# A change to a kernel

A Trainium2 kernel in raw Bass. Each change is traced through the code before it is run; then its result is given, and at the end why.

## The inputs

From the reference program:

~~~python
D_MODEL = 1024
BATCH = 1
SEQ = 256
DEPTH = 2
CHUNK = 64
N_MIXERS = 2
DA_HEADS = 8
DA_HEAD_DIM = 64
DA_V_DIM = 2 * DA_HEAD_DIM
DA_PROJ = 3 * DA_HEADS * 2 * DA_HEAD_DIM
Q_BLOCK = 128
GLA_HEADS = 4
GLA_KEY_WIDTH = D_MODEL // 2
GLA_VAL_WIDTH = D_MODEL
GLA_DK = GLA_KEY_WIDTH // GLA_HEADS
GLA_DV = GLA_VAL_WIDTH // GLA_HEADS
GLA_PROJ = 2 * GLA_KEY_WIDTH + 2 * GLA_VAL_WIDTH
GLA_GATE_RANK = 16
GLA_TAU = 16.0
FFN_DIM = 2816
N_EXPERTS = 8
TOP_K = 2
EXPERT_DIM = 3584
EXPERT_BLOCK = 256
NORM_EPS = 1e-6
kernel_name = "hybrid_diffattn_gla_moe_adaln_encoder"
_drawn_inputs = setup_inputs
def setup_inputs(seed: int = 0) -> dict:
    key = jax.random.key(seed)
    ks = iter(jax.random.split(key, 40))
    n_a = (DEPTH + 1) // 2
    n_b = DEPTH // 2
    D = D_MODEL
    def nrm(shape, scale):
        return jax.random.normal(next(ks), shape, jnp.float32) * scale
    def gain(shape):
        return 1.0 + nrm(shape, 0.05)
    return {
        "x": nrm((BATCH, SEQ, D), 1.0),
        "c": nrm((BATCH, D), 1.0),
        "ada_w": nrm((DEPTH, D, 6 * D), D ** -0.5),
        "ada_b": nrm((DEPTH, 6 * D), 0.02),
        "norm1_g": gain((DEPTH, D)),
        "norm2_g": gain((DEPTH, D)),
        "da_w_in": nrm((n_a, D, DA_PROJ), D ** -0.5),
        "da_q_gain": gain((n_a, 2, DA_HEAD_DIM)),
        "da_k_gain": gain((n_a, 2, DA_HEAD_DIM)),
        "da_lam_q1": nrm((n_a, DA_HEAD_DIM), 0.1),
        "da_lam_k1": nrm((n_a, DA_HEAD_DIM), 0.1),
        "da_lam_q2": nrm((n_a, DA_HEAD_DIM), 0.1),
        "da_lam_k2": nrm((n_a, DA_HEAD_DIM), 0.1),
        "da_subln_g": gain((n_a, DA_V_DIM)),
        "da_w_out": nrm((n_a, DA_HEADS * DA_V_DIM, D), (DA_HEADS * DA_V_DIM) ** -0.5),
        "gla_w_in": nrm((n_b, D, GLA_PROJ), D ** -0.5),
        "gla_w_a1": nrm((n_b, D, GLA_GATE_RANK), D ** -0.5),
        "gla_w_a2": nrm((n_b, GLA_GATE_RANK, GLA_KEY_WIDTH), GLA_GATE_RANK ** -0.5),
        "gla_b_a": nrm((n_b, GLA_KEY_WIDTH), 0.1),
        "gla_out_g": gain((n_b, GLA_DV)),
        "gla_w_out": nrm((n_b, GLA_VAL_WIDTH, D), GLA_VAL_WIDTH ** -0.5),
        "ffn_w1": nrm((n_a, D, FFN_DIM), D ** -0.5),
        "ffn_w3": nrm((n_a, D, FFN_DIM), D ** -0.5),
        "ffn_w2": nrm((n_a, FFN_DIM, D), FFN_DIM ** -0.5),
        "moe_router": nrm((n_b, D, N_EXPERTS), D ** -0.5),
        "moe_w1": nrm((n_b, N_EXPERTS, D, EXPERT_DIM), D ** -0.5),
        "moe_w3": nrm((n_b, N_EXPERTS, D, EXPERT_DIM), D ** -0.5),
        "moe_w2": nrm((n_b, N_EXPERTS, EXPERT_DIM, D), EXPERT_DIM ** -0.5),
    }
def setup_inputs(seed=0):
    import zlib
    import numpy as np
    out = dict(_drawn_inputs(seed))
    spreads = {}
    factors = {'da_k_gain': 3.006, 'da_lam_q1': 6.995, 'da_lam_k1': 8.0}
    for name, (base, spread) in spreads.items():
        noise = np.random.default_rng([zlib.crc32(name.encode()), seed]).standard_normal(out[name].shape)
        drawn = base * np.exp(spread * noise) if base else spread * noise
        out[name] = __import__('jax').numpy.asarray(drawn.astype(out[name].dtype))
    for name, factor in factors.items():
        out[name] = (out[name] * factor).astype(out[name].dtype)
    return out
~~~

## The kernel

This version passes the check below. Parts that the changes do not touch are left out, as marked.

~~~python
import math
from contextlib import ExitStack
import concourse.bass as bass
from concourse import mybir
ALU = mybir.AluOpType
ACT = mybir.ActivationFunctionType
AX_X = mybir.AxisListType.X
F32 = mybir.dt.float32
F32R = mybir.dt.float32r
I32 = mybir.dt.int32
P = 128
D = 1024
S = 256
TT = S // P
KT = D // P
# ... lines 16 to 27 left out
NE = 8
EF = 3584
FW = 512
# ... lines 31 to 37 left out
SLOT = KT * FW
SUB = 1024
PPC = SLOT // SUB
PIECES = 5
# ... lines 42 to 49 stand in the diff
    for f in range(NCH):
        order += [("w1", f), next(ada), ("w3", f), next(ada)]
        if f:
            order += [("w2", f - 1)]
    order += [("w2", NCH - 1)]
# ... lines 55 to 61 left out
def stream_of_expert():
    order = []
# ... lines 64 to 68 left out
def build(nc, t):
    order = stream_before_experts()
    index = {key: i for i, key in enumerate(order)}
# ... lines 72 to 83 left out
    FQ = len(fpieces)
# ... lines 85 to 88 left out
    SPREAD_AT = 5
    PT_AT = g_last["w3", 0] + 5
# ... lines 91 to 97 stand in the diff
            return ctx.enter_context(nc.sbuf_tensor(name, shape, dt))
        def sem(name):
            return ctx.enter_context(nc.semaphore(name))
        with ExitStack() as of_mixers:
            def sb_mixer(name, shape):
                return of_mixers.enter_context(nc.sbuf_tensor(name, shape, F32))
# ... lines 104 to 107 left out
            hT = sb_mixer("hT", [P, KT, S])
            halves = sb_mixer("halves", [P, P])
            dist = sb_mixer("dist", [P, S])
# ... lines 111 to 119 left out
        ident = sb("ident", [P, P])
        ones = sb("ones", [P, P])
        tri = sb("tri", [P, P])
        slot_no = sb("slot_no", [P, P])
        NPAR = 8 + 16 + 16 + 96 + 5
        par = sb("par", [P, NPAR])
# ... lines 126 to 132 stand in the diff
        eps = sb("eps", [P, 4])
        gq = sb("gq", [P, 8])
        rstd = sb("rstd", [P, KT, S])
        work = sb("work", [P, 2, 2048])
        small = sb("small", [P, 2, 16])
# ... lines 138 to 141 left out
        posx = sb("posx", [P, 2, TT, NE])
        rt = sb("rt", [P, 9, TT * NE])
        Pm = sb("Pm", [P, TT, P], F32R)
        PmT = sb("PmT", [P, S], F32R)
        with ExitStack() as of_trunk:
            xT = of_trunk.enter_context(nc.sbuf_tensor("xT", [P, KT, S], F32))
            sq = of_trunk.enter_context(nc.sbuf_tensor("sq", [P, KT, S], F32))
# ... lines 149 to 157 stand in the diff
        s_const = sem("s_const")
        s_constv = sem("s_constv")
        s_tp = sem("s_tp")
        s_par = sem("s_par")
        s_cact = sem("s_cact")
# ... lines 163 to 168 stand in the diff
        s_root = sem("s_root")
        s_hp = sem("s_hp")
        s_h = sem("s_h")
        s_fill = sem("s_fill")
        s_evac = sem("s_evac")
# ... lines 174 to 209 left out
        s_st = sem("s_st")
        s_go = sem("s_go")
# ... lines 212 to 217 stand in the diff
        s_ht = sem("s_ht")
        s_hth = sem("s_hth")
        s_htl = sem("s_htl")
# ... lines 221 to 224 left out
        s_lgm = sem("s_lgm")
        s_rexp = sem("s_rexp")
# ... lines 227 to 229 left out
        w_free = sem("w_free")
# ... lines 231 to 247 left out
        s_xt2 = sem("s_xt2")
        s_xa = sem("s_xa")
# ... lines 250 to 255 left out
        s_achain = sem("s_achain")
        s_gchain = sem("s_gchain")
# ... lines 258 to 264 stand in the diff
        wa2 = work[0:GLA_RANK, 1, 1536:2048]
        x_rows = work[:, :, 0:D]
        def att(h):
            w = work[:, h % 2, :]
# ... lines 269 to 286 left out
        x_acc = rstd[:, :, :].rearrange("p (t k) s -> p t (k s)", t=TT)
# ... lines 288 to 291 left out
        before, lower_e = work[:, 1, 0:P], work[:, 1, P:P + NE * NE].rearrange("p (e o) -> p e o", e=NE)
# ... lines 293 to 295 left out
        cmp_a = ada_acc[:, 0, 0:128].rearrange("p (t e o) -> p t e o", t=TT, e=NE)
        cmp_b = ada_acc[:, 0, 128:256].rearrange("p (t e o) -> p t e o", t=TT, e=NE)
# ... lines 298 to 303 left out
        def source(key):
            kind, i = key
# ... lines 306 to 319 left out
        def slot_view(i, k, n):
            return ring[:, i % SLOTS, 0:k * n].rearrange("p (k n) -> p k n", k=k)
        def expert_source(e, i):
            what, c, part = eorder[i]
            own = slice(e, e + 1) if isinstance(e, int) else bass.ds(e, 1)
# ... lines 325 to 333 left out
        def raw_tile(q):
            kind, f, j = fpieces[q]
# ... lines 336 to 348 left out
        def wait_landed(eng, i):
            eng.wait_ge(landed[i % SLOTS], 16 * (i // SLOTS + 1))
        block = ctx.enter_context(nc.Block())
        @block.sync
        def _(sp):
            sp.dma_start(x_rows, t["x"][0].rearrange("(t p) d -> p t d", p=P)).then_inc(s_small, 16)
            for r, name in ((88, "da_q_gain"), (89, "da_k_gain")):
                sp.dma_start(row_a[r:r + 1, :], t[name].rearrange("o m d -> o (m d)")).then_inc(s_small, 16)
            sp.dma_start(row_a[90:91, :], t["da_subln_g"]).then_inc(s_small, 16)
            sp.dma_start(row_a[91:93, :], t["gla_out_g"].rearrange("o (k p) -> (o k) p", p=P)).then_inc(s_small, 16)
            for j, name in enumerate(("da_lam_q1", "da_lam_k1", "da_lam_q2", "da_lam_k2")):
# ... lines 360 to 366 stand in the diff
                else:
                    sp.wait_ge(s_fill, 2 * proj_rank[key])
            def load(i, key):
                if i >= SLOTS:
                    wait_used(order[i - SLOTS])
                src, k, n = source(key)
                sp.dma_start(slot_view(i, k, n), src).then_inc(landed[i % SLOTS], 16)
            for i, key in enumerate(order):
                load(i, key)
                if key == ("w1", 1):
                    sp.wait_ge(s_o, H)
# ... lines 378 to 384 stand in the diff
                    if at - SLOTS < PRE:
                        wait_used(order[at - SLOTS])
                    else:
                        sp.wait_ge(slot_left, at - SLOTS - PRE + 1)
                    src, k, n = expert_source(m, i)
                    sp.dma_start(slot_view(at, k, n), src).then_inc(landed[at % SLOTS], 16)
            sp.wait_ge(s_fin, 1)
            for tt in range(TT):
                sp.dma_start(t["out"][0, tt * P:(tt + 1) * P, :], x_acc[:, tt, :]).then_inc(s_out, 16)
            sp.wait_ge(s_out, 16 * TT)
        @block.gpsimd
        def _(pool):
            n = [0]
            def link(ins):
                n[0] += 1
                ins.then_inc(s_gchain, 1)
                pool.wait_ge(s_gchain, n[0])
            nc.gpsimd.memset(ident[:], 0.0).then_inc(s_gchain, 1)
            nc.gpsimd.memset(ones[:], 1.0).then_inc(s_gchain, 1)
# ... lines 404 to 412 left out
            link(nc.gpsimd.iota(dist_i, pattern=[[-1, S]], base=P, channel_multiplier=1))
            link(nc.gpsimd.iota(slot_i, pattern=[[1, S]], base=0, channel_multiplier=0))
# ... lines 415 to 420 stand in the diff
                                    pattern=[[1, P]], channel_multiplier=-1)
            nc.gpsimd.affine_select(out=lower_e, in_=lower_e, compare_op=ALU.is_gt, fill=0.0, base=0,
                                    pattern=[[1, NE], [-1, NE]], channel_multiplier=0).then_inc(s_tables, 1)
            pool.wait_ge(s_xa, 4)
            for m in range(1, NE):
                for n in range(4):
                    tt, half = divmod(n, 2)
                    dst = x_acc[:, tt, half * 512:(half + 1) * 512]
                    pool.wait_ge(s_scb, 4 * (m - 1) + n + 1)
                    nc.gpsimd.tensor_tensor(dst, dst, scattered[:, n % 2, :], ALU.add).then_inc(s_add, 1)
        @block.tensor
        def _(pe):
            mm = nc.tensor.matmul
# ... lines 434 to 437 left out
            nc.tensor.transpose(psum[7][:, 128:176], row_b[0:48, :], ident[0:48, 0:48]).then_inc(s_tp, 1)
            for b in range(4):
                for j in range(2):
                    for i in range(TT):
                        last = nc.tensor.transpose(psum[b][:, j * S + i * P:j * S + (i + 1) * P],
                                                   x_rows[:, i, (2 * b + j) * P:(2 * b + j + 1) * P], ident[:])
# ... lines 444 to 455 stand in the diff
                    pe.wait_ge(s_sq, 8 * n + k + 1)
                    last = mm(psum[6][:, 0:S], ones[:], sq[:, k, :], start=(k == 0), stop=(k == KT - 1))
                if k == KT - 1:
                    last.then_inc(s_ssq, 1)
            def half_project(key, ready, token_major, g):
# ... lines 461 to 465 left out
                if f >= 4:
                    pe.wait_ge(s_evac, f - 3)
# ... lines 468 to 481 left out
            def project(key, ready, token_major):
                for g in range(2):
                    half_project(key, ready, token_major, g)
            def qk_sums(f):
                pe.wait_ge(s_qsq, f + 1)
                if f >= 2:
# ... lines 488 to 498 stand in the diff
                    qk_sums(2 * (i - 1))
                    qk_sums(2 * (i - 1) + 1)
                if i in (2, 4):
                    turn_third(0, 1 + i // 2)
            turn_third(0, 4)
# ... lines 504 to 512 left out
            def turn_map(h):
# ... lines 514 to 519 left out
                nc.tensor.transpose(psum[4][:, 2 * P:3 * P], a["d1"][:, P:S], ident[:]).then_inc(s_pt, 1)
# ... lines 521 to 528 left out
            def head_sums(g):
                pe.wait_ge(s_oe, 2 * g + 2)
                mm(psum[SUB_BANKS[g]][:, :], ones[:], sq[:, 2 * g:2 * g + 2, :], start=True, stop=True).then_inc(s_oss, 1)
            pe.wait_ge(s_qn, 8)
            pe.wait_ge(s_evac, 12)
# ... lines 534 to 552 left out
            def hidden(what, f, j):
# ... lines 554 to 560 left out
                for k in range(KT):
                    if g == 0:
                        pe.wait_ge(s_h, 8 + k + 1)
# ... lines 564 to 567 left out
                last.then_inc(w_free, 1)
            def ffn_out(f):
                n = ffn_width(f) // P
                for j in range(n):
# ... lines 572 to 587 left out
                    last.then_inc(w_free, 1)
            for f in range(NCH):
# ... lines 590 to 592 left out
                if f:
                    ffn_out(f - 1)
# ... lines 595 to 601 stand in the diff
            last.then_inc(s_a1, 1)
            h2 = (hT, s_h, 16)
            project(("in1", 0), h2, False)
            turn_third(1, 4)
# ... lines 606 to 671 left out
            pe.wait_ge(s_evac, 24)
# ... lines 673 to 690 left out
            project(("out1", 0), (oT, s_gn, 0), False)
            half_project(("out1", 1), (oT, s_gn, 0), False, 0)
# ... lines 693 to 728 stand in the diff
                            for tt in range(TT):
                                last = mm(psum[bank][:, k * P:(k + 1) * P], h[:, tt, own], Pm[:, tt, :],
                                          start=(tt == 0), stop=(tt == TT - 1))
                    last.then_inc(s_gt, 1)
            def spread(m):
                pe.wait_ge(s_eye, m)
                for n in range(4):
                    tt, half = divmod(n, 2)
                    to, own = PmT[:, tt * P:(tt + 1) * P], slice(half * 512, (half + 1) * 512)
                    mm(psum[2 + n][:, :], to, hg_1[0][:, (m - 1) % 2, own], start=True, stop=False)
                    mm(psum[2 + n][:, :], to, hg_1[1][:, (m - 1) % 2, own], start=False, stop=True).then_inc(s_sct, 1)
# ... lines 740 to 747 left out
            def expert(m):
                for q in range(EQ):
# ... lines 750 to 792 left out
                    last.then_inc(w_free, 1)
# ... lines 794 to 808 left out
                    if q == GAIN_AT and m == 0:
                        pe.wait_ge(s_dg, 1)
                        for k in range(KT):
                            last = mm(psum[6 + k // 4][:, (k % 4) * P:(k % 4 + 1) * P], ones[:], diag[:, k, :],
                                      start=True, stop=True)
                        last.then_inc(s_g2, 1)
                    if q == GATHER_AT and m + 1 < NE + OVER:
                        gather(m + 1)
# ... lines 817 to 823 stand in the diff
            pe.wait_ge(s_ovf, 1)
            more = [pe.value_load(ovi[0:1, o:o + 1], min_val=1, max_val=2) for o in range(OVER)]
# ... lines 826 to 832 left out
        def _(act):
            A = nc.scalar.activation
            n_link = [0]
            def link(ins):
                n_link[0] += 1
                ins.then_inc(s_achain, 1)
                act.wait_ge(s_achain, n_link[0])
# ... lines 840 to 843 left out
            rows(row_a, 24, t["norm2_g"].rearrange("l (k p) -> (l k) p", p=P), 16)
            rows(row_a, 40, t["ada_b"][0:1].rearrange("l (k p) -> (l k) p", p=P), 48)
# ... lines 846 to 851 stand in the diff
                if n == 0:
                    act.wait_ge(s_constv, 1)
                for k in range(KT):
                    act.wait_ge(s_x, 8 * n + k + 1)
                    A(sq[:, k, :], xT[:, k, :], ACT.Square).then_inc(s_sq, 1)
            tiles_done = [0]
            def split_up_to(q_end):
                while tiles_done[0] <= min(q_end, FQ - 1):
                    q = tiles_done[0]
                    kind, f, j = fpieces[q]
                    wait_landed(act, index[kind, f])
                    act.wait_ge(w_free, q + 1)
                    A(split_tile(w_hi, q), raw_tile(q), ACT.Copy).then_inc(hi_done, 1)
                    tiles_done[0] += 1
# ... lines 866 to 872 stand in the diff
                        A(hg_hi[:, k, :], sq[:, k, :], ACT.Identity, bias=mod[:, l, c + k:c + k + 1]).then_inc(s_nr, 1)
                    else:
                        A(hT[:, k, :], hT[:, k, :], ACT.Identity, bias=mod[:, l, c + k:c + k + 1]).then_inc(s_h, 1)
            def evac(f, dst, func=ACT.Copy):
                act.wait_ge(s_fill, f + 1)
                A(dst, psum[f % 4][:, :], func).then_inc(s_evac, 1)
            def root(dst, src, kind):
                A(dst, src, ACT.Sqrt, bias=eps[:, kind:kind + 1]).then_inc(s_root, 1)
            def load_sqrt_table():
# ... lines 882 to 888 stand in the diff
                    act.wait_ge(s_qn, f - 1)
                root(rstd[:, 2 * (f % 2) + 2:2 * (f % 2) + 4, :], psum[4 + f % 2][:, :], 1)
            for b in range(4):
                act.wait_ge(s_xt, b + 1)
                A(xT[:, 2 * b:2 * b + 2, :], psum[b][:, :], ACT.Copy).then_inc(s_x, 2)
# ... lines 894 to 899 stand in the diff
                if f < 4:
# ... lines 901 to 903 left out
                A(sq[:, 2 * (f % 4):2 * (f % 4) + 2, :], psum[f % 4][:, :], ACT.Square).then_inc(s_qsq, 1)
# ... lines 905 to 922 left out
            def head_rstd():
                for g in range(4):
                    act.wait_ge(s_oss, g + 1)
                    A(rstd[:, 2 * g:2 * g + 2, :], psum[SUB_BANKS[g]][:, :], ACT.Ln, bias=eps[:, 2:3]).then_inc(s_achain, 1)
                n_link[0] += 4
                act.wait_ge(s_achain, n_link[0])
                for g in range(4):
                    A(rstd[:, 2 * g:2 * g + 2, :], rstd[:, 2 * g:2 * g + 2, :], ACT.Exp, scale=-0.5).then_inc(s_root, 1)
            def head_out(h):
# ... lines 932 to 935 left out
                A(oT[:, h, :], psum[5][:, 0:S], ACT.Copy).then_inc(s_oe, 1)
# ... lines 937 to 979 left out
            A(dd[:, :, :], dd[:, :, :], ACT.Exp).then_inc(s_ed, 1)
# ... lines 981 to 984 left out
            A(kdt[:, 4:8, :], psum[5][:, :], ACT.Copy).then_inc(s_kde, 1)
# ... lines 986 to 989 left out
            def take_head(g):
                act.wait_ge(s_go, g + 1)
                A(rstd[:, 2 * g:2 * g + 2, :], psum[6 + g % 2][:, :], ACT.Square)
                A(oT[:, 2 * g:2 * g + 2, :], psum[6 + g % 2][:, :], ACT.Copy).then_inc(s_goe, 1)
# ... lines 994 to 1011 left out
            def split_to(Q_end, m_end):
                while tiles_done[0] <= min(Q_end, piece_no(m_end, EQ - 1)):
# ... lines 1014 to 1017 left out
                    act.wait_ge(w_free, Q + 1)
                    A(w_hi[:, Q % PIECES, :], raw_piece(m, q), ACT.Copy).then_inc(hi_done, 1)
                    tiles_done[0] += 1
            act.wait_ge(s_gn, 8)
# ... lines 1022 to 1038 stand in the diff
                for g in range(2):
                    last = A(hg_1[0][:, m % 2, g * 512:(g + 1) * 512], psum[g][:, :], ACT.Copy)
                last.then_inc(s_gh, 1)
            def take_spread(m, n):
# ... lines 1043 to 1045 left out
                A(scattered[:, n % 2, :], psum[2 + n][:, :], ACT.Copy).then_inc(s_scb, 1)
            def high_out(m):
                act.wait_ge(s_yt, m + 1)
                act.wait_ge(s_gge, m + 1)
                for half in range(2):
                    own = slice(half * 512, (half + 1) * 512)
                    last = A(hg_1[0][:, m % 2, own], y_raw[:, own], ACT.Copy, scale=gcol[:, 0:1])
                last.then_inc(s_yh, 1)
            def load_over(e, m, i):
# ... lines 1055 to 1057 left out
                act.dma_start(slot_view(at, k, n), src).then_inc(landed[at % SLOTS], 16)
            def expert(m, over=None):
# ... lines 1060 to 1064 left out
                for q in range(EQ):
# ... lines 1066 to 1072 left out
                    if q == g_first["w3", c] and what == "w3":
                        act.wait_ge(w_free, PIECES + piece_no(m, q))
# ... lines 1075 to 1085 left out
                    if q == PT_AT + 1:
                        act.wait_ge(s_gg, m + 1)
                        A(PmT[:, :], psum[7][:, 0:S], ACT.Copy)
                        A(gcol[:, :], psum[7][:, S:S + 1], ACT.Copy).then_inc(s_gge, 1)
# ... lines 1090 to 1120 left out
        def _(dve):
            v = nc.vector
            n_link = [0]
            def link(ins):
                n_link[0] += 1
# ... lines 1126 to 1131 stand in the diff
            v.tensor_scalar(gq[:, 0:1], par[:, QG:QG + 1], 1.0, None, ALU.mult)
            v.tensor_scalar(gq[:, 1:2], par[:, QG + 1:QG + 2], math.sqrt(DH), None, ALU.mult)
            v.tensor_scalar(gq[:, 2:3], par[:, QG + 2:QG + 3], (1.0 - LAMBDA_INIT) * math.sqrt(P), None, ALU.mult)
            link(v.tensor_scalar(gq[:, 3:5], par[:, QG + 3:QG + 5], math.sqrt(DV), None, ALU.mult))
# ... lines 1136 to 1141 stand in the diff
            link(v.memset(dist[0:64, 192:256], HIDDEN))
            dve.wait_ge(s_small, 16 * 14)
            v.tensor_tensor(lam_pr[:, 0, :], lam_in[:, 0, :], lam_in[:, 1, :], ALU.mult)
            link(v.tensor_tensor(lam_pr[:, 1, :], lam_in[:, 2, :], lam_in[:, 3, :], ALU.mult))
            v.tensor_reduce(lam[:, 0:2], lam_pr, AX_X, ALU.add).then_inc(s_lam, 1)
            dve.wait_ge(s_lam, 1)
            dve.sem_inc(s_constv, 1)
            dve.wait_ge(s_lame, 1)
# ... lines 1150 to 1164 stand in the diff
                            dve.wait_ge(s_modp, n - 1)
                        v.tensor_scalar(acc, w[:, 0, :], c_act[:, 0:1], None, ALU.mult).then_inc(s_ada, 1)
                    else:
                        dve.wait_ge(s_ada, chunk * (KT - 1) + k)
                        step = v.scalar_tensor_tensor(acc, w[:, k, :], c_act[:, k:k + 1], acc, ALU.mult, ALU.add)
                        if k == KT - 1:
                            step.then_inc(ada_used, 1)
                        else:
                            step.then_inc(s_ada, 1)
                    ada_done[0] += 1
            def mod_third(l, third):
                dve.wait_ge(s_modp, 6 * l + third + 1)
                m = mod[:, l, 8 * third:8 * third + 8]
                for half in range(2):
                    last = v.tensor_reduce(m[:, 4 * half:4 * half + 4],
                                           psum[6 + half][:, :].rearrange("p (j c) -> p j c", j=4), AX_X, ALU.add)
                link(last)
                v.tensor_tensor(m, m, par[:, AB + 48 * l + 8 * third:AB + 48 * l + 8 * third + 8],
# ... lines 1183 to 1198 stand in the diff
                    dve.wait_ge(w_free, PIECES + FQ)
# ... lines 1200 to 1213 stand in the diff
                dve.wait_ge(s_evac, f + 1)
                dst = (bufA if f < 4 else bufB)[:, 2 * (f % 4):2 * (f % 4) + 2, :]
                r = rstd[:, 2 * (f % 2) + 2:2 * (f % 2) + 4, :]
                link(v.reciprocal(r, r))
# ... lines 1218 to 1224 left out
            def biased(h):
# ... lines 1226 to 1238 left out
                v.tensor_reduce(nm[:, 2:4], a["t0"], AX_X, ALU.max, negate=True).then_inc(s_mx, 1)
            def differ(h):
# ... lines 1241 to 1251 left out
                v.scalar_tensor_tensor(a["d0"], a["t0"][:, 1, :], nm[:, 13:14], a["d0"], ALU.mult,
                                       ALU.add).then_inc(s_pd, 1)
# ... lines 1254 to 1276 left out
            def residual(l, f0):
                dve.wait_ge(s_mod, 6 * l + 3)
                for g in range(4):
                    f = f0 + g
                    dve.wait_ge(s_fill, f + 1)
                    for j in range(2):
# ... lines 1283 to 1285 left out
                        if j == 0:
                            last.then_inc(s_x, 1)
                    last.then_inc(s_evac, 1)
                    dve.wait_ge(s_evac, f + 1)
                    dve.sem_inc(s_x, 1)
# ... lines 1291 to 1295 left out
            for k in range(KT):
                dve.wait_ge(s_nr, k + 1)
                v.scalar_tensor_tensor(hg_lo[:, k, :], sq[:, k, :], mod[:, 0, 24 + k:25 + k],
                                       hg_hi[:, k, :].bitcast(F32), ALU.add, ALU.subtract).then_inc(s_h, 1)
            for q, (what, f, j) in enumerate(fpieces):
                split_up_to(q + AHEAD)
                if what == "w3":
# ... lines 1303 to 1309 left out
                    v.tensor_tensor(hid_lo[:, f % 2, j // 2, o:o + S], prod_f[:, g % 4, :],
                                    hid_hi[:, f % 2, j // 2, o:o + S].bitcast(F32), ALU.subtract).then_inc(s_hidl, 1)
# ... lines 1312 to 1315 left out
            for m in range(KT):
                if m < 6:
                    dve.wait_ge(s_y, m // 2 + 1)
                else:
                    dve.wait_ge(w_free, PIECES + FQ)
                v.scalar_tensor_tensor(xT[:, m, :], psum[m // 2][:, (m % 2) * S:(m % 2 + 1) * S],
                                       mod[:, 0, 40 + m:41 + m], xT[:, m, :], ALU.mult, ALU.add).then_inc(s_x, 1)
            gains(2)
            invert_root(2)
# ... lines 1325 to 1331 stand in the diff
                v.scalar_tensor_tensor(le[:, tt, :], lz[:, tt, :], -1.0, lz[:, tt, :], ALU.mult, ALU.max).then_inc(s_zb, 1)
            dve.wait_ge(s_ln, 1)
            v.scalar_tensor_tensor(la, lz, 0.0, le, ALU.min, ALU.subtract).then_inc(s_la, 1)
            ada_steps(KT)
# ... lines 1336 to 1338 left out
            v.tensor_tensor(d16, b16[:, :, CHUNK - 1:CHUNK].to_broadcast([P, GH * NC, CHUNK]), b16,
                            ALU.subtract).then_inc(s_dd, 1)
            dve.wait_ge(s_evac, 20)
# ... lines 1342 to 1366 left out
            for g in range(GH):
# ... lines 1368 to 1372 left out
                dve.wait_ge(s_evac, 25 + g)
# ... lines 1374 to 1381 left out
            r3 = [rt[:, j, :].rearrange("p (t e) -> p t e", t=TT) for j in range(9)]
            sel, tmp, ex, lg = r3[0], r3[3], r3[4], r3[5]
# ... lines 1384 to 1419 stand in the diff
                for tt in range(TT):
                    last = v.tensor_scalar(Pm[:, tt, :], slot_no[:], posx[:, int(m >= NE), tt, own], None, ALU.is_equal)
                last.then_inc(s_P, 1)
            def gates_of(e):
# ... lines 1424 to 1429 stand in the diff
                link(v.tensor_scalar(gate[:, tt, :], ex[:, tt, :], mx[:, 4 + tt:5 + tt], None, ALU.mult))
            gates_of(0)
# ... lines 1432 to 1435 left out
            def overflow_table():
# ... lines 1437 to 1448 left out
                v.tensor_copy(ovi[:, :], rt[:, 5, 0:2 * OVER]).then_inc(s_ovf, 1)
            def split_to(Q_end, m_end):
                while tiles_done[0] <= min(Q_end, piece_no(m_end, EQ - 1)):
# ... lines 1452 to 1454 left out
                    v.tensor_tensor(w_lo[:, Q % PIECES, :], raw_piece(m, q), w_hi[:, Q % PIECES, :].bitcast(F32),
                                    ALU.subtract).then_inc(lo_done, 1)
# ... lines 1457 to 1462 left out
            def raw_out(m):
                dve.wait_ge(w_free, PIECES + piece_no(m, EQ))
                for half in range(2):
                    own = slice(half * 512, (half + 1) * 512)
                    last = v.tensor_tensor(y_raw[:, own], psum[2 + half][:, :], g2bc[:, own], ALU.mult)
                last.then_inc(s_yt, 1)
            def low_out(m):
                dve.wait_ge(s_yh, m + 1)
                for half in range(2):
                    own = slice(half * 512, (half + 1) * 512)
# ... lines 1473 to 1475 left out
            def expert(m, over=None):
                m_end = max(m, NE - 1)
                split_to(piece_no(m, AHEAD - 1), m_end)
                for q in range(EQ):
# ... lines 1480 to 1492 left out
                    if q - 1 in TURN_AT:
                        turn = TURN_AT[q - 1]
                        dve.wait_ge(s_hdh, ECH * m + turn + 1)
                        for b in range(parts_of(turn)):
                            own = slice(b * 512, (b + 1) * 512)
# ... lines 1498 to 1511 left out
                if m >= NE - 1:
# ... lines 1513 to 1516 left out
                    for n in range(4):
                        tt, half = divmod(n, 2)
# ... lines 1519 to 1557 left out
~~~

## The check

Each version is built for the chip and then run in the instruction-level simulator with its race detector on. The run must end, and the outputs must be finite and agree with the reference within bounds. A version can fail by a data race, a semaphore race, a deadlock, NaN or inf, wrong values, a read of memory that it has not written, or a refusal by the build. The simulator fills memory that was never written with NaN and refuses most reads of bytes that still belong to an earlier tile.

## Change 1, to the kernel above

~~~diff
--- before.py
+++ after.py
@@ -42,8 +42,9 @@
 OVER = 3
 AHEAD = PIECES - 1
 def stream_before_experts():
-    ada = iter([("ada0", i) for i in range(12)] + [("ada1", i) for i in range(12)])
-    order = [next(ada) for _ in range(4)]
+    ada = iter([("ada0", i) for i in range(4, 12)] + [("ada1", i) for i in range(12)])
+    by_columns = [("ada0", i) for i in (2, 3, 0, 1)]
+    order = list(by_columns)
     for i in range(6):
         order += [("in0", i), next(ada)]
     order += [("out0", i) for i in range(2)]
@@ -91,7 +92,9 @@
     GAIN_AT = g_last["w3", 1] + 5
     GATHER_AT = g_last["w3", ECH - 1] + 5
     proj_rank = {k: i + 1 for i, k in enumerate([k for k in order if k[0][:-1] in ("in", "out")])}
-    ada_rank = {k: i + 1 for i, k in enumerate([k for k in order if k[0].startswith("ada")])}
+    by_columns = order[0:4]
+    ada_order = [k for k in order if k[0].startswith("ada") and k not in by_columns]
+    ada_rank = {k: i + 1 for i, k in enumerate(ada_order)}
     ROOT = {"norm0": 0, "qk": 1, "sub": 9, "norm1": 13, "norm2": 14, "gla": 15, "norm3": 19}
     with ExitStack() as ctx:
         def sb(name, shape, dt=F32):
@@ -126,7 +129,7 @@
         C0, N1, N2, AB, QG = 0, 8, 24, 40, 136
         c_act = sb("c_act", [P, KT])
         lam = sb("lam", [P, 4])
-        router = sb("router", [P, KT, NE])
+        fold = sb("fold", [P, NE])
         mod = sb("mod", [P, 2, 48])
         ada_acc = sb("ada_acc", [P, 2, 1024])
         cols = sb("cols", [P, 4, KT])
@@ -149,9 +152,14 @@
         h_lo = sb("h_lo", [P, TT, D], F32R)
         h_hi = sb("h_hi", [P, TT, D], F32R)
         SUB_BANKS = (6, 0, 1, 2)
+        ROW_BANKS = (4, 5, 2, 3)
+        X_BANKS = (4, 5, 7, 4)
+        H_BANKS = (2, 3, 4, 5)
         psum = [ctx.enter_context(nc.psum_tensor(f"bank{i}", [P, 512], F32)) for i in range(8)]
         s_small = sem("s_small")
         s_late = sem("s_late")
+        s_blank = sem("s_blank")
+        s_router = sem("s_router")
         landed = [sem(f"landed{i}") for i in range(SLOTS)]
         s_ada = sem("s_ada")
         ada_used = sem("ada_used")
@@ -163,6 +171,9 @@
         s_xt = sem("s_xt")
         s_x = sem("s_x")
         s_modp = sem("s_modp")
+        s_cwide = sem("s_cwide")
+        s_row = sem("s_row")
+        s_rowe = sem("s_rowe")
         s_mod = sem("s_mod")
         s_sq = sem("s_sq")
         s_ssq = sem("s_ssq")
@@ -212,6 +223,8 @@
         s_goe = sem("s_goe")
         s_gss = sem("s_gss")
         s_gn = sem("s_gn")
+        s_lgr = sem("s_lgr")
+        s_lge = sem("s_lge")
         s_lg = sem("s_lg")
         s_sel = sem("s_sel")
         s_pos = sem("s_pos")
@@ -258,7 +271,10 @@
         dist_i = sq[:, 0, :].bitcast(I32)
         slot_i = sq[:, 1, :].bitcast(I32)
         row_a, row_b = sq[:, 2, 0:P], sq[:, 3, 0:P]
+        c_wide = work[:, 0, 1024:1280].rearrange("p (k c) -> p k c", k=KT)
         lam_in = sq[:, 4, :].rearrange("p (j d) -> p j d", j=4)
+        router = dist[:, :].rearrange("p (k n) -> p k n", k=KT)
+        logits = ada_acc[:, 1, 0:S]
         lam_pr = sq[:, 5, 0:2 * DH].rearrange("p (j d) -> p j d", j=2)
         ba_row = work[:, 0, 1280:1792]
         wa1 = work[:, 0, 1792:1920].rearrange("p (k n) -> p k n", k=KT)
@@ -360,7 +376,9 @@
                 sp.dma_start(lam_in[:, j, :], t[name][0:1, :].to_broadcast([P, DH])).then_inc(s_small, 16)
             def wait_used(key):
                 kind, f = key
-                if kind.startswith("ada"):
+                if key in by_columns:
+                    sp.wait_ge(s_row, by_columns.index(key) + 1)
+                elif kind.startswith("ada"):
                     sp.wait_ge(ada_used, ada_rank[key])
                 elif kind in ("w1", "w3", "w2"):
                     sp.wait_ge(lo_done, fpiece[kind, f, ffn_width(f) // P - 1] + 1)
@@ -378,7 +396,8 @@
                     sp.dma_start(ba_row[:, :], t["gla_b_a"][0:1, :].to_broadcast([P, 512])).then_inc(s_late, 16)
                     sp.dma_start(wa1[:, :, :], t["gla_w_a1"][0].rearrange("(k p) n -> p k n", p=P)).then_inc(s_late, 16)
                     sp.dma_start(wa2[:, :], t["gla_w_a2"][0]).then_inc(s_late, 16)
-                    sp.dma_start(router[:, :, :], t["moe_router"][0].rearrange("(k p) n -> p k n", p=P)).then_inc(s_late, 16)
+            sp.wait_ge(s_blank, 1)
+            sp.dma_start(router[:, :, 0:NE], t["moe_router"][0].rearrange("(k p) n -> p k n", p=P)).then_inc(s_router, 16)
             for m in range(NE):
                 for i in range(PER):
                     at = ring_slot(m, i)
@@ -415,6 +434,8 @@
             for j, width in enumerate((D, DH, P, DV)):
                 last = nc.gpsimd.memset(eps[:, j:j + 1], width * EPS)
             last.then_inc(s_const, 1)
+            pool.wait_ge(w_free, PIECES + FQ)
+            nc.gpsimd.memset(dist[:, :], 0.0).then_inc(s_blank, 1)
             pool.wait_ge(s_gn, 8)
             link(nc.gpsimd.memset(lower_e, 1.0))
             nc.gpsimd.affine_select(out=before, in_=ones[:], compare_op=ALU.is_gt, fill=0.0, base=0,
@@ -444,12 +465,28 @@
                 last.then_inc(s_xt, 1)
             def turn_third(l, third):
                 n = 6 * l + third
-                pe.wait_ge(ada_used, 2 * n + 2)
-                if n:
-                    pe.wait_ge(s_mod, n)
+                pe.wait_ge(ada_used, 2 * n - 2)
+                pe.wait_ge(s_mod, n)
                 for j in range(8):
                     last = nc.tensor.transpose(psum[6 + j // 4][:, (j % 4) * P:(j % 4 + 1) * P],
                                                ada_acc[:, n % 2, j * P:(j + 1) * P], ident[:])
+                last.then_inc(s_modp, 1)
+            def row_of_third(r):
+                i = index[by_columns[r]]
+                w = slot_view(i, KT, FW)
+                wait_landed(pe, i)
+                if r >= 2:
+                    pe.wait_ge(s_x, 8)
+                for k in range(KT):
+                    j = k % 4
+                    last = mm(psum[ROW_BANKS[r]][32 * j:32 * (j + 1), :], c_wide[:, k, :], w[:, k, :],
+                              start=(k < 4), stop=(k >= 4))
+                last.then_inc(s_row, 1)
+            def columns_of_third(r):
+                pe.wait_ge(s_rowe, 2 * r + 2)
+                for j in range(8):
+                    last = mm(psum[6][:, 8 * r + j:8 * r + j + 1], ada_acc[:, r, j * P:(j + 1) * P], ones[:, 0:1],
+                              start=True, stop=True)
                 last.then_inc(s_modp, 1)
             def norm_sums(n, tiles=range(KT)):
                 for k in tiles:
@@ -488,11 +525,16 @@
                     pe.wait_ge(s_root, ROOT["qk"] + f - 1)
                 mm(psum[4 + f % 2][:, :], halves[:], sq[:, 2 * (f % 4):2 * (f % 4) + 2, :],
                    start=True, stop=True).then_inc(s_qss, 1)
+            pe.wait_ge(s_par, 1)
+            pe.wait_ge(s_cwide, 1)
+            row_of_third(0)
             norm_sums(0)
-            pe.wait_ge(s_par, 1)
+            row_of_third(1)
             pe.wait_ge(s_root, ROOT["norm0"] + 1)
-            turn_third(0, 0)
-            turn_third(0, 1)
+            columns_of_third(0)
+            row_of_third(2)
+            row_of_third(3)
+            columns_of_third(1)
             for i in range(6):
                 project(("in0", i), (hT, s_h, 0), token_major=(i >= 4))
                 if 1 <= i <= 4:
@@ -595,7 +637,7 @@
                     turn_third(*((0, 5) if f == 1 else (1, f - 2)))
             ffn_out(NCH - 1)
             norm_sums(2)
-            pe.wait_ge(s_late, 64)
+            pe.wait_ge(s_late, 48)
             for k in range(KT):
                 pe.wait_ge(s_h, 16 + k + 1)
                 last = mm(psum[4][0:GLA_RANK, 0:S], wa1[:, k, :], hT[:, k, :], start=(k == 0), stop=(k == KT - 1))
@@ -693,36 +735,47 @@
             norm_sums(3, range(0, 2))
             half_project(("out1", 1), (oT, s_gn, 0), False, 1)
             norm_sums(3, range(2, KT))
-            for tt in range(TT):
-                for k in range(KT):
-                    pe.wait_ge(s_h, 24 + k + 1)
-                    last = mm(psum[4][:, tt * NE:(tt + 1) * NE], hT[:, k, tt * P:(tt + 1) * P], router[:, k, :],
-                              start=(k == 0), stop=(k == KT - 1))
-            last.then_inc(s_lg, 1)
-            pe.wait_ge(s_evac, 32)
             def tokens_first(n, src, bank, done):
                 tt, half = divmod(n, 2)
                 for k in range(4):
                     last = nc.tensor.transpose(psum[bank][:, k * P:(k + 1) * P],
                                                src[:, half * 4 + k, tt * P:(tt + 1) * P], ident[:])
                 last.then_inc(done, 1)
+            pe.wait_ge(s_x, 32)
             for n in range(4):
-                tokens_first(n, hT, n, s_ht)
-            for n in range(4):
-                if n >= 2:
-                    pe.wait_ge(s_xa, n - 1)
-                tokens_first(n, xT, 5 + n % 2, s_xt2)
+                if n == 3:
+                    pe.wait_ge(s_xa, 1)
+                tokens_first(n, xT, X_BANKS[n], s_xt2)
+            pe.wait_ge(s_router, 16)
+            for k in range(KT):
+                j = k % 4
+                pe.wait_ge(s_h, 24 + k + 1)
+                last = mm(psum[6][32 * j:32 * (j + 1), 0:S], router[:, k, :], hT[:, k, :], start=(k < 4), stop=(k >= 4))
+            last.then_inc(s_lgr, 1)
+            pe.wait_ge(s_evac, 32)
+            tokens_first(0, hT, H_BANKS[0], s_ht)
+            pe.wait_ge(s_lge, 1)
+            pe.wait_ge(s_xa, 4)
+            for tt in range(TT):
+                last = mm(psum[7][:, S + tt * NE:S + (tt + 1) * NE], logits[:, tt * P:(tt + 1) * P], fold[:],
+                          start=True, stop=True)
+            last.then_inc(s_lg, 1)
+            for n in (1, 2):
+                tokens_first(n, hT, H_BANKS[n], s_ht)
             pe.wait_ge(s_tables, 1)
             pe.wait_ge(s_sel, 1)
             selT = rt[:, 0, :].rearrange("p (t e) -> p t e", t=TT)
             mm(psum[7][:, 0:NE], before, selT[:, 0, :], start=True, stop=True)
             mm(psum[7][:, NE:2 * NE], before, selT[:, 1, :], start=True, stop=False)
-            mm(psum[7][:, NE:2 * NE], ones[:], selT[:, 0, :], start=False, stop=True)
+            mm(psum[7][:, NE:2 * NE], ones[:], selT[:, 0, :], start=False, stop=True).then_inc(s_pos, 1)
             mm(psum[7][:, 2 * NE:3 * NE], ones[:], selT[:, 0, :], start=True, stop=False)
             mm(psum[7][:, 2 * NE:3 * NE], ones[:], selT[:, 1, :], start=False, stop=True).then_inc(s_pos, 1)
+            tokens_first(3, hT, H_BANKS[3], s_ht)
             def gather(m):
                 pe.wait_ge(s_P, m + 1)
                 for h, banks in ((h_hi, (0, 1)), (h_lo, (6, 7))):
+                    if m == 0 and h is h_lo:
+                        pe.wait_ge(s_htl, 4)
                     for g, bank in enumerate(banks):
                         for k in range(4):
                             own = slice((4 * g + k) * P, (4 * g + k + 1) * P)
@@ -817,7 +870,6 @@
                 if m >= NE - 1:
                     spread(m + 1)
             pe.wait_ge(s_hth, 4)
-            pe.wait_ge(s_htl, 4)
             gather(0)
             for m in range(NE):
                 expert(m)
@@ -846,6 +898,7 @@
             rows(row_b, 0, t["ada_b"][1:2].rearrange("l (k p) -> (l k) p", p=P), 48)
             act.wait_ge(s_par, 1)
             A(c_act[:], par[:, C0:C0 + KT], ACT.Silu).then_inc(s_cact, 1)
+            A(c_wide[:, :, 0:1], par[:, C0:C0 + KT].rearrange("p (k o) -> p k o", o=1), ACT.Silu).then_inc(s_cwide, 1)
             act.wait_ge(s_lam, 1)
             A(lam[:, 2:4], lam[:, 0:2], ACT.Exp).then_inc(s_lame, 1)
             def squares(n):
@@ -866,7 +919,7 @@
             def shift(n):
                 l, second = divmod(n, 2)
                 c = 24 if second else 0
-                act.wait_ge(s_mod, 6 * l + (4 if second else 1))
+                act.wait_ge(s_mod, 6 * l + (4 if second else 1) if n else 2)
                 for k in range(KT):
                     act.wait_ge(s_hp, 8 * n + k + 1)
                     if n == 1:
@@ -882,7 +935,7 @@
                 link(A(small[:, 0, 14:15], eps[:, 0:1], ACT.Sqrt))
             def norm_root(n):
                 act.wait_ge(s_ssq, n + 1)
-                root(rstd[:, 0, :], psum[6][:, 0:S], 0)
+                root(sq[:, 0, :] if n == 3 else rstd[:, 0, :], psum[6][:, 0:S], 0)
             def qk_root(f):
                 act.wait_ge(s_qss, f + 1)
                 if f >= 2:
@@ -894,6 +947,10 @@
             act.wait_ge(s_const, 1)
             squares(0)
             norm_root(0)
+            for r in range(4):
+                act.wait_ge(s_row, r + 1)
+                A(ada_acc[:, r // 2, (r % 2) * FW:(r % 2 + 1) * FW], psum[ROW_BANKS[r]][:, :],
+                  ACT.Copy).then_inc(s_rowe, 1)
             shift(0)
             for f in range(8):
                 act.wait_ge(s_fill, f + 1)
@@ -1022,17 +1079,19 @@
             split_to(piece_no(0, AHEAD - 1), NE - 1)
             squares(3)
             norm_root(3)
+            for n in range(4):
+                act.wait_ge(s_xt2, n + 1)
+                tt, half = divmod(n, 2)
+                A(x_acc[:, tt, half * 512:(half + 1) * 512], psum[X_BANKS[n]][:, :], ACT.Copy).then_inc(s_xa, 1)
             shift(3)
+            act.wait_ge(s_lgr, 1)
+            A(logits, psum[6][:, 0:S], ACT.Copy).then_inc(s_lge, 1)
             for n in range(4):
                 act.wait_ge(s_ht, n + 1)
                 tt, half = divmod(n, 2)
-                A(h_hi[:, tt, half * 512:(half + 1) * 512], psum[n][:, :], ACT.Copy).then_inc(s_hth, 1)
-            for n in range(4):
-                act.wait_ge(s_xt2, n + 1)
-                tt, half = divmod(n, 2)
-                A(x_acc[:, tt, half * 512:(half + 1) * 512], psum[5 + n % 2][:, :], ACT.Copy).then_inc(s_xa, 1)
+                A(h_hi[:, tt, half * 512:(half + 1) * 512], psum[H_BANKS[n]][:, :], ACT.Copy).then_inc(s_hth, 1)
             act.wait_ge(s_lgm, 1)
-            A(rt[:, 4, :], rt[:, 3, :], ACT.Exp).then_inc(s_rexp, 1)
+            A(rt[:, 4, :], rt[:, 4, :], ACT.Exp).then_inc(s_rexp, 1)
             link(A(small[:, 1, 15:16], ones[:, 0:1], ACT.Silu))
             def gathered(m):
                 act.wait_ge(s_gt, 2 * m + 1)
@@ -1126,6 +1185,7 @@
                 ins.then_inc(s_chain, 1)
                 dve.wait_ge(s_chain, n_link[0])
             dve.wait_ge(s_tp, 1)
+            v.memset(c_wide, 0.0)
             v.tensor_copy(par[:, 0:88], psum[7][:, 0:88])
             v.tensor_copy(par[:, 136:141], psum[7][:, 88:93])
             link(v.tensor_copy(par[:, 88:136], psum[7][:, 128:176]))
@@ -1136,6 +1196,7 @@
             v.memset(rt[:, 8, :], 0.0).then_inc(s_par, 1)
             dve.wait_ge(s_const, 1)
             v.tensor_copy(slot_no[:], slot_i[:, 0:P])
+            v.tensor_reduce(fold[:], ident[:, :].rearrange("p (j c) -> p c j", j=4)[:, 0:NE, :], AX_X, ALU.add)
             link(v.tensor_copy(dist[:], dist_i))
             link(v.tensor_scalar(tri[:], tri[:], 1.0 / GLA_TAU, None, ALU.mult))
             link(v.scalar_tensor_tensor(dist[:], dist[:], -1.0, dist[:], ALU.mult, ALU.min))
@@ -1150,15 +1211,14 @@
             link(v.tensor_tensor(lam[:, 0:1], lam[:, 3:4], lam[:, 2:3], ALU.subtract))
             link(v.tensor_scalar(lam[:, 0:1], lam[:, 0:1], -LAMBDA_INIT, None, ALU.add))
             dve.wait_ge(s_cact, 1)
-            ada_order = [key for key in order if key[0].startswith("ada")]
             ada_done = [0]
             def ada_steps(count):
                 for _ in range(count):
                     chunk, k = divmod(ada_done[0], KT)
                     key = ada_order[chunk]
-                    n = chunk // 2
+                    n = 6 * int(key[0][3]) + key[1] // 2
                     w = slot_view(index[key], KT, FW)
-                    acc = ada_acc[:, n % 2, (chunk % 2) * FW:(chunk % 2 + 1) * FW]
+                    acc = ada_acc[:, n % 2, (key[1] % 2) * FW:(key[1] % 2 + 1) * FW]
                     if k == 0:
                         wait_landed(dve, index[key])
                         if n >= 2:
@@ -1183,16 +1243,17 @@
                                 ALU.add).then_inc(s_mod, 1)
             def gains(n):
                 l, second = divmod(n, 2)
-                dve.wait_ge(s_mod, 6 * l + (5 if second else 2))
+                dve.wait_ge(s_mod, 6 * l + (5 if second else 2) if n else 1)
                 c = 32 if second else 8
                 g = (N2 if second else N1) + 8 * l
                 link(v.scalar_tensor_tensor(cols[:, n, :], mod[:, l, c:c + 8], 1.0, par[:, g:g + 8], ALU.add, ALU.mult))
                 link(v.tensor_scalar(cols[:, n, :], cols[:, n, :], math.sqrt(D), None, ALU.mult))
             def invert_root(n):
                 dve.wait_ge(s_root, ROOT[f"norm{n}"] + 1)
-                link(v.reciprocal(rstd[:, 0, :], rstd[:, 0, :]))
+                r = sq[:, 0, :] if n == 3 else rstd[:, 0, :]
+                link(v.reciprocal(r, r))
             def normalise(n):
-                r = rstd[:, 0, :]
+                r = sq[:, 0, :] if n == 3 else rstd[:, 0, :]
                 if n == 3:
                     dve.wait_ge(s_fill, 8 * (n + 1))
                 if n == 2:
@@ -1200,14 +1261,15 @@
                 for k in range(KT):
                     v.scalar_tensor_tensor((sq if n == 1 else hT)[:, k, :], xT[:, k, :], cols[:, n, k:k + 1], r, ALU.mult,
                                            ALU.mult).then_inc(s_hp, 1)
-            ada_steps(2 * KT)
+            def third_in_columns(r, third):
+                dve.wait_ge(s_modp, r + 1)
+                v.tensor_tensor(mod[:, 0, 8 * third:8 * third + 8], psum[6][:, 8 * r:8 * r + 8],
+                                par[:, AB + 8 * third:AB + 8 * third + 8], ALU.add).then_inc(s_mod, 1)
             invert_root(0)
-            ada_steps(KT)
-            mod_third(0, 0)
-            ada_steps(KT)
-            mod_third(0, 1)
+            third_in_columns(0, 1)
             gains(0)
             normalise(0)
+            third_in_columns(1, 0)
             ada_steps(2 * KT)
             for f in range(8):
                 dve.wait_ge(s_root, ROOT["qk"] + f + 1)
@@ -1325,7 +1387,7 @@
             normalise(2)
             mod_third(1, 4)
             ada_steps(KT)
-            dve.wait_ge(s_late, 64)
+            dve.wait_ge(s_late, 48)
             for tt in range(TT):
                 dve.wait_ge(s_z, tt + 1)
                 link(v.tensor_tensor(lz[:, tt, :], psum[4 + tt][:, :], ba_row[:, :], ALU.add))
@@ -1384,36 +1446,25 @@
             mx = rt[:, 6, :]
             dve.wait_ge(s_tables, 1)
             dve.wait_ge(s_lg, 1)
-            link(v.tensor_copy(lg, psum[4][:, 0:TT * NE].rearrange("p (t e) -> p t e", t=TT)))
+            link(v.tensor_copy(lg, psum[7][:, S:S + TT * NE].rearrange("p (t e) -> p t e", t=TT)))
+            all_pairs = [P, TT, NE, NE]
+            mine = rt[:, 5, :].rearrange("p (t e o) -> p t e o", t=TT, o=1).to_broadcast(all_pairs)
+            other = rt[:, 5, :].rearrange("p (t o e) -> p t o e", t=TT, o=1).to_broadcast(all_pairs)
+            lower = lower_e.rearrange("p (t e) o -> p t e o", t=1).to_broadcast(all_pairs)
+            v.tensor_tensor(cmp_a, other, mine, ALU.is_gt)
+            link(v.tensor_tensor(cmp_b, other, mine, ALU.is_equal))
+            link(v.tensor_tensor(cmp_b, cmp_b, lower, ALU.mult))
+            link(v.tensor_tensor(cmp_a, cmp_a, cmp_b, ALU.add))
+            link(v.tensor_reduce(tmp, cmp_a, AX_X, ALU.add))
+            v.tensor_scalar(sel, tmp, 1.5, None, ALU.is_lt).then_inc(s_sel, 1)
+            link(v.tensor_reduce(mx[:, 0:TT], lg, AX_X, ALU.max, negate=True))
             for tt in range(TT):
-                mine = rt[:, 5, tt * NE:(tt + 1) * NE].rearrange("p (e o) -> p e o", o=1).to_broadcast([P, NE, NE])
-                other = rt[:, 5, tt * NE:(tt + 1) * NE].rearrange("p (o e) -> p o e", o=1).to_broadcast([P, NE, NE])
-                link(v.tensor_tensor(cmp_a[:, tt], other, mine, ALU.is_gt))
-                link(v.tensor_tensor(cmp_b[:, tt], other, mine, ALU.is_equal))
-                link(v.tensor_tensor(cmp_b[:, tt], cmp_b[:, tt], lower_e, ALU.mult))
-                link(v.tensor_tensor(cmp_a[:, tt], cmp_a[:, tt], cmp_b[:, tt], ALU.add))
-                link(v.tensor_reduce(tmp[:, tt, :], cmp_a[:, tt], AX_X, ALU.add))
-                link(v.tensor_reduce(mx[:, tt:tt + 1], lg[:, tt, :], AX_X, ALU.max, negate=True))
-            link(v.tensor_scalar(sel, tmp, 1.5, None, ALU.is_lt))
-            dve.sem_inc(s_sel, 1)
-            for tt in range(TT):
-                link(v.tensor_scalar(tmp[:, tt, :], lg[:, tt, :], mx[:, tt:tt + 1], None, ALU.add))
-            dve.sem_inc(s_lgm, 1)
-            for n in range(4):
-                tt, half = divmod(n, 2)
-                own = slice(half * 512, (half + 1) * 512)
-                dve.wait_ge(s_hth, n + 1)
-                dve.wait_ge(s_xt2, 4)
-                v.tensor_tensor(h_lo[:, tt, own], psum[n][:, :], h_hi[:, tt, own].bitcast(F32),
-                                ALU.subtract).then_inc(s_htl, 1)
-            dve.wait_ge(s_rexp, 1)
-            link(v.tensor_tensor(ex, ex, sel, ALU.mult))
+                last = v.tensor_scalar(ex[:, tt, :], lg[:, tt, :], mx[:, tt:tt + 1], None, ALU.add)
+            last.then_inc(s_lgm, 1)
+            dve.wait_ge(s_sel, 1)
             dve.wait_ge(s_pos, 1)
-            over_b = rt[:, 8, 0:NE]
-            link(v.tensor_scalar(over_b, psum[7][:, 2 * NE:3 * NE], P + 0.5, None, ALU.is_gt))
             pos = psum[7][:, 0:TT * NE].rearrange("p (t e) -> p t e", t=TT)
             link(v.scalar_tensor_tensor(tmp, pos, 1.0, sel, ALU.add, ALU.mult))
-            v.tensor_scalar(posx[:, 1, :, :], tmp, -1.0 - P, None, ALU.add)
             link(v.tensor_scalar(posx[:, 0, :, :], tmp, -1.0, None, ALU.add))
             def dispatch(m, e):
                 own = slice(e, e + 1) if isinstance(e, int) else bass.ds(e, 1)
@@ -1424,6 +1475,19 @@
                 own = slice(e, e + 1) if isinstance(e, int) else bass.ds(e, 1)
                 v.tensor_copy(gsel[:, :], gate[:, :, own].rearrange("p t o -> p (t o)")).then_inc(s_gs, 1)
             dispatch(0, 0)
+            v.tensor_scalar(posx[:, 1, :, :], tmp, -1.0 - P, None, ALU.add)
+            over_b = rt[:, 8, 0:NE]
+            dve.wait_ge(s_pos, 2)
+            link(v.tensor_scalar(over_b, psum[7][:, 2 * NE:3 * NE], P + 0.5, None, ALU.is_gt))
+            dve.wait_ge(s_xt2, 4)
+            for n in range(4):
+                tt, half = divmod(n, 2)
+                own = slice(half * 512, (half + 1) * 512)
+                dve.wait_ge(s_hth, n + 1)
+                v.tensor_tensor(h_lo[:, tt, own], psum[H_BANKS[n]][:, :], h_hi[:, tt, own].bitcast(F32),
+                                ALU.subtract).then_inc(s_htl, 1)
+            dve.wait_ge(s_rexp, 1)
+            link(v.tensor_tensor(ex, ex, sel, ALU.mult))
             link(v.tensor_reduce(mx[:, 2:4], ex, AX_X, ALU.add))
             link(v.reciprocal(mx[:, 4:6], mx[:, 2:4]))
             for tt in range(TT):
~~~

### Trace

**Step 1. The hunks.**
1. `order` starts with ada0 2, 3, 0, 1 (`by_columns`); these leave `ada_rank`.
2. SBUF `router` is replaced by `fold`. New are `ROW_BANKS`, `X_BANKS`, `H_BANKS` and seven semaphores.
3. Views: `c_wide` in `work[:, 0, 1024:1280]`, `router` on `dist`, `logits` on `ada_acc[:, 1, 0:S]`.
4. SP: `wait_used` on `s_row`; the router DMA moves behind `s_blank`. Pool: memset of `dist`.
5. PE: `turn_third` waits, `row_of_third`, `columns_of_third`, `s_late` 48, new router and transpose sequence, second `s_pos` increment, `s_htl` wait moved into `gather`.
6. ACT: `c_wide` Silu, `shift` wait, norm 3 root into `sq[:, 0, :]`, row copies, reordered `x_acc`/`logits`/`h_hi` copies, Exp in place.
7. DVE: `c_wide` memset, `fold`, `ada_steps` indices, `gains` wait, `third_in_columns`, batched selection, moved `h_lo` block.

**Step 2. `c_wide`.** Shape [128, 8, 32]; columns 1024:1280 miss `x_rows` (0:1024) and `ba_row` (1280 on). The DVE memset stands before a `link` and the `s_par` increment. ACT waits `s_par` and then writes column 0; PE waits `s_cwide`. Every byte read is written first.

**Step 3. `row_of_third`.** k = 0..3 write partitions 0, 32, 64, 96 with `start=True`; k = 4..7 accumulate. The Trainium skill, "PSUM — Partial Sum Buffer", states that groups in different quadrants of one bank are independent, so each quadrant holds k and k+4. The output [32, 512] fits one bank. Rows 0, 1 use banks 4, 5; rows 2, 3 use banks 2, 3 behind `pe.wait_ge(s_x, 8)`, which the four x copies (+2 each) reach. `start` covers all 128 partitions, so ACT's copy reads written data. The Trainium skill, "TensorE: Matmul & The Clock Gate", lists column tiles at 0/32/64/96, but also notes a hardware bug on quadrant 3; whether the build accepts an output at 96 is not shown.

**Step 4. `columns_of_third`.** r = 0 waits `s_rowe` 2, r = 1 waits 4. Summing all partitions of `ada_acc[:, r]` against `ones[:, 0:1]` adds the four partial rows; the other rows are zero. Bank 6 is free of the norm root through `pe.wait_ge(s_root, ROOT["norm0"] + 1)`. r = 0 holds chunks 2, 3 (third 1) and r = 1 holds chunks 0, 1 (third 0), matching `third_in_columns(0, 1)` and `(1, 0)`.

**Step 5. Bank 6, reader against second writer.** DVE's `third_in_columns(0, 1)` waits `s_modp` 1 and reads `psum[6][:, 0:8]`, then increments `s_mod` to 1. PE's `columns_of_third(1)` writes `psum[6][:, 8:16]`. Is that write ordered with the read? PE's waits between the two calls are `wait_landed`, `s_x` 8 and `s_rowe` 4. `s_rowe` comes from ACT's copy loop, whose only wait is `s_row`, which comes from PE. ACT waits on `s_mod` only later, in `shift(0)`. Do the slot DMAs carry an order? For `SLOTS` of 4 or more they have no wait; for a smaller ring they wait `s_row`, again PE. The old `turn_third` had `pe.wait_ge(s_mod, n)` for this purpose, and `columns_of_third` has none. The bytes are disjoint, but both accesses span all four quadrants. The Trainium skill, "PSUM — Partial Sum Buffer", states that two engines on one bank and quadrant collide even on disjoint columns. The pair is unordered on every schedule: a bank conflict.

**Step 6. Counts.** `turn_third(0, 2)`: chunks ada0 4, 5 have ranks 1, 2, and `2 * n - 2` = 2. For n = 11 the wait is 20, equal to the 8 + 12 chunks. `s_mod` 2 precedes the first transposes into bank 6. `gains(0)` waits 1 (scale, third 1) and `shift(0)` waits 2 (third 0). `ada_steps` chunk 0 has n = 2, writes `ada_acc[:, 0]` behind `s_modp` 1; n = 3 waits 2. `s_late` has three DMAs left, 48. All agree.

**Step 7. Projections after the rows.** The first projection reuses banks 0–3 behind `s_h`, which follows ACT's row copies and `shift(0)`. `qk_sums` on banks 4, 5 comes after `columns_of_third(1)` and its `s_rowe` 4. No overlap remains.

**Step 8. `router` on `dist`.** Pool waits `w_free` at `PIECES + FQ`, the end of the FFN, long after attention's use of `dist`. SP waits `s_blank` and writes columns 0:8 of each 32; PE waits `s_router` 16. Can SP's wait deadlock? All of `order` is issued before it, and the FFN needs nothing later. Whether `dist` is read in the GLA part lies in left-out lines. `fold[p, c]` is 1 where p mod 32 = c, which adds the four partial logits; it is written before a `link`.

**Step 9. Final sequence, banks.** `s_x` 32 marks the last residual. x transposes go to 4, 5, 7, then 4 behind `s_xa` 1. `x_acc` aliases `rstd`, and the norm 3 root now goes to `sq[:, 0, :]`, after `s_ssq` shows that the sums have read `sq`. The router matmuls on bank 6 wait `s_h` 25 on, which follows ACT's root read. The logits matmul into bank 7 waits `s_xa` 4. `H_BANKS` 4 and 5 are written after that same wait. DVE's copy of `lg` precedes `s_sel`, which PE awaits. The earlier use of banks 4, 5, 7 in GLA is left out, as are the last accesses to `rstd` there.

**Step 10. Bank 7 and `s_pos`.** The third matmul now increments `s_pos` to 1. DVE waits 1 and reads `psum[7][:, 0:16]`, while PE goes on without a wait to the two matmuls into columns 16:24 of the same bank. Nothing orders them, and they start close together. This is a second bank conflict of the kind in step 5. The first of those matmuls has `start=True`, which clears bits but leaves the data.

**Step 11. Selection and `gather(0)`.** `cmp_a` is covered by the `link` on the next instruction. `tmp` is read for `sel`, then rewritten after `dve.wait_ge(s_sel, 1)`. `ex` is written, signalled by `s_lgm`, and read after `s_rexp`. `gather(0)` writes banks 6, 7 behind `s_htl` 4, which follows the `over_b` read with its `link`; banks 0, 1 are no longer in `H_BANKS`. `logits` in `ada_acc[:, 1]` is apart from `cmp_a` in `ada_acc[:, 0]`. No cycle appears: `dispatch(0, 0)` needs only `s_pos` 1, and the fourth h transpose waits on nothing from DVE.

**Step 12. Weighing.** Counts, values and first writes close. Two PE-write against DVE-read pairs on one PSUM bank have no ordering on any schedule: bank 6 in step 5, met first, and bank 7 in step 10. A refusal of the output at partition 96 would come earlier but is only possible. The change could pass only if disjoint columns were not counted as a conflict. The forecast is a data race, as a bank conflict on bank 6 between `columns_of_third(1)` and `third_in_columns(0, 1)`.

Verdict before the run: it fails with a data race (chance of passing: 27 in 100).

### Result

The version failed with a data race.

~~~text
PsumBankConflict: PSUM bank conflict (core 0): PE WRITE(bank6) and the earlier DVE READ(bank6) both use PSUM bank 6, partitions 0-31, and nothing orders them: the earlier instruction is DVE instruction #22 and engine PE is only synchronized with DVE instructions through #18.
Prior Instruction I-15128 : DVE TensorTensor wait:S[s_modp]>=1 out=[dt.float32@mod_set+8:[[96, 128], [1, 8]]] in=[dt.float32@bank6_set:[[512, 128], [1, 8]], dt.float32@par_set+48:[[141, 128], [1, 8]]] op=AluOpType.add  update:S[s_mod]++1
Current Instruction I-694 :  PE Matmult wait:S[s_rowe]>=4 out=[dt.float32@bank6_set+8:[[512, 128], [1, 1]]] in=[dt.float32@ones_set:[[128, 128], [1, 1]], dt.float32@ada_acc_set+1024:[[2048, 128], [1, 128]]] start_tensor_calc=True stop_tensor_calc=True tile_size=(128, 128) tile_position=(0, 0) 
~~~

## Trying a fix

Step 5: DVE instruction #22, I-15128, is `third_in_columns(0, 1)` reading bank 6; I-694, waiting for `s_rowe` 4, is `columns_of_third(1)`; PE is synchronized only through #18. A `s_mod` wait supplies the order. Step 10's bank 7 pair gets `s_pos` 2.

~~~diff
--- before.py
+++ after.py
@@ -485,4 +485,6 @@
             def columns_of_third(r):
                 pe.wait_ge(s_rowe, 2 * r + 2)
+                if r:
+                    pe.wait_ge(s_mod, r)
                 for j in range(8):
                     last = mm(psum[6][:, 8 * r + j:8 * r + j + 1], ada_acc[:, r, j * P:(j + 1) * P], ones[:, 0:1],
@@ -1463,5 +1465,5 @@
             last.then_inc(s_lgm, 1)
             dve.wait_ge(s_sel, 1)
-            dve.wait_ge(s_pos, 1)
+            dve.wait_ge(s_pos, 2)
             pos = psum[7][:, 0:TT * NE].rearrange("p (t e) -> p t e", t=TT)
             link(v.scalar_tensor_tensor(tmp, pos, 1.0, sel, ALU.add, ALU.mult))
~~~

`s_mod` 1 follows DVE's read, which needs only `s_modp` 1 and the norm root, so PE's new wait closes no cycle. `s_pos` 2 follows PE's last bank 7 sum, and PE reaches it without needing `dispatch(0, 0)`. Both pairs are then ordered. The remaining risk is a fault that the early stop hid, likely in left-out GLA accesses to `dist`, `rstd` or banks 4, 5 and 7; passing is more likely than not. Chance of passing: 75 in 100.

The patched version passed the check.

The run confirms that PE's second column write now follows DVE's bank 6 read, and that nothing else printed or left out fails this check; nothing ran on a chip. The patch cures the fault but gives up the early `s_pos` read, whose pair no run tested alone. Alternatively, the totals could wait for `s_P` 1 (not run). The try's "needs only `s_modp` 1 and the norm root" is too narrow: waits such as `dve.wait_ge(s_cact, 1)` also precede that read.

## Why change 1 failed

The rule comes from the Trainium skill, "PSUM — Partial Sum Buffer": accesses by two engines to one bank and quadrant must be kept apart in time, even on disjoint columns. The replaced `turn_third(0, 1)` was protected by `pe.wait_ge(s_mod, n)`.

On a chip, an overlap in time would raise `PSUM_COLLISION` and could corrupt the read; whether the two overlap depends on timing (not run).

The trace in hindsight. Step 5 decided it, naming the reported pair and the missing `s_mod` wait.

Step 11 is false in "the fourth h transpose waits on nothing from DVE": it stands behind `pe.wait_ge(s_sel, 1)`, which DVE increments. No cycle follows, since `s_sel` depends on `s_tables` and `s_lg`, not on that transpose. The same sentence's "needs only `s_pos` 1" is too narrow: DVE also waits for `s_tables`, `s_lg` and `s_sel` before `dispatch(0, 0)`, and none of these depends on a later PE step.

The doubt of steps 3 and 12 is settled for the build: the output at partition 96 was accepted, as the run reached `columns_of_third(1)`. That settles nothing about the chip. Step 10's conflict was never reported, and the patched version orders that pair by making DVE wait for `s_pos` 2.

Step 7 rested on the left-out body of `half_project`; steps 8 and 9 rested on left-out GLA lines.

To carry over. When a change packs two matmul results into different columns of one PSUM bank, or signals a reader before PE has finished with that bank, check that each later PE write waits on the reader's completion or goes to another bank or quadrant, or that the reader waits for PE's last write there. Disjoint columns on the same quadrants give no protection, and the rule holds for any two of PE, ACT and DVE, two reads included.
